# A change to a kernel

A Trainium2 kernel in Tile for eight cores. Each change is traced through the code before it is run; then its result is given, and at the end why.

## The inputs

From the reference program:

~~~python
D_MODEL = 1024
BATCH = 1
SEQ = 256
DEPTH = 1
ATT_HEADS = 8
ATT_HEAD_DIM = 64
ATT_WIDTH = ATT_HEADS * ATT_HEAD_DIM
MOBA_BLOCK = 256
MOBA_TOPK = 3
MOBA_QBLOCK = 16
ROPE_THETA = 10000.0
HGRN_HEADS = 4
HGRN_KEY_DIM = 128
HGRN_VAL_DIM = 128
HGRN_FDIM = HGRN_HEADS * HGRN_KEY_DIM
HGRN_VDIM = HGRN_HEADS * HGRN_VAL_DIM
HGRN_CHUNK = 64
N_EXPERTS = 32
TOP_K = 4
D_EXPERT = 1024
SWIGLU_LIMIT = 7.0
SWIGLU_ALPHA = 1.702
MOE_BLOCK = 128
RMS_EPS = 1e-6
NEG = -1e30
IN_WIDTHS = [ATT_WIDTH, ATT_WIDTH, ATT_WIDTH,
             HGRN_FDIM, HGRN_FDIM, HGRN_VDIM, HGRN_VDIM,
             D_MODEL, D_MODEL]
D_IN = sum(IN_WIDTHS)
IN_SPLITS = list(np.cumsum(IN_WIDTHS)[:-1].tolist())
kernel_name = 'hybrid_moba_hgrn2_moe_block'
_drawn_inputs = setup_float32
def setup_float32(seed: int = 0) -> dict:
    key = jax.random.key(0)
    ks = jax.random.split(key, 16)
    f32 = jnp.float32
    nrm = lambda k, shape, s: jax.random.normal(k, shape, f32) * s
    return {
        'x': jax.random.normal(ks[0], (BATCH, SEQ, D_MODEL), f32),
        'norm1_w': 1.0 + nrm(ks[1], (DEPTH, D_MODEL), 0.02),
        'w_in': nrm(ks[2], (DEPTH, D_MODEL, D_IN), D_MODEL ** -0.5),
        'moba_up': nrm(ks[3], (DEPTH, ATT_WIDTH, D_MODEL), ATT_WIDTH ** -0.5),
        'hgrn_lb_logits': nrm(ks[4], (DEPTH + 1, HGRN_FDIM), 0.1),
        'hgrn_norm_w': 1.0 + nrm(ks[5], (DEPTH, HGRN_VDIM), 0.02),
        'hgrn_up': nrm(ks[6], (DEPTH, HGRN_VDIM, D_MODEL), HGRN_VDIM ** -0.5),
        'w_out': nrm(ks[7], (DEPTH, D_MODEL, D_MODEL), D_MODEL ** -0.5),
        'norm2_w': 1.0 + nrm(ks[8], (DEPTH, D_MODEL), 0.02),
        'router_w': nrm(ks[9], (DEPTH, D_MODEL, N_EXPERTS), D_MODEL ** -0.5),
        'router_b': nrm(ks[10], (DEPTH, N_EXPERTS), 0.01),
        'w_gate_up': nrm(ks[11], (DEPTH, N_EXPERTS, D_MODEL, 2 * D_EXPERT), D_MODEL ** -0.5),
        'b_gate_up': nrm(ks[12], (DEPTH, N_EXPERTS, 2 * D_EXPERT), 0.01),
        'w_down': nrm(ks[13], (DEPTH, N_EXPERTS, D_EXPERT, D_MODEL), D_EXPERT ** -0.5),
        'b_down': nrm(ks[14], (DEPTH, N_EXPERTS, D_MODEL), 0.01),
        'final_norm_w': 1.0 + nrm(ks[15], (D_MODEL,), 0.02),
    }
def setup_float32(seed=0):
    import zlib
    import numpy as np
    out = dict(_drawn_inputs(seed))
    spreads = {}
    factors = {'hgrn_lb_logits': 3.13,
     'hgrn_norm_w': 2.697,
     'b_gate_up': 8.0,
     'b_down': 8.0,
     'final_norm_w': 2.867}
    for name, (base, spread) in spreads.items():
        noise = np.random.default_rng([zlib.crc32(name.encode()), seed]).standard_normal(out[name].shape)
        drawn = base * np.exp(spread * noise) if base else spread * noise
        out[name] = __import__('jax').numpy.asarray(drawn.astype(out[name].dtype))
    for name, factor in factors.items():
        out[name] = (out[name] * factor).astype(out[name].dtype)
    return out
def setup_inputs():
    return {k: jnp.asarray(v).astype(jnp.bfloat16) for k, v in setup_float32(0).items()}
~~~

## The kernel

This version passes the check below. Parts that the changes do not touch are left out, as marked.

~~~python
import numpy as np
import concourse.bass as bass
from concourse import mybir
from contextlib import ExitStack
from concourse.kernels.custom_comms.operand import DstId, remote_transfer
from concourse.libnrt import PhysicalAddress, TRN2_NUM_CORES_PER_NODE, get_dma_mask_from_physical, logical_to_physical_core_id
E8 = ("core_a", "core_b", "hbm")
E4 = ("core_b", "hbm")
BF = mybir.dt.bfloat16
FP = mybir.dt.float16
F32 = mybir.dt.float32
ACT = mybir.ActivationFunctionType
ALU = mybir.AluOpType
AX = mybir.AxisListType
EPS = 1e-6
RING = 8
EXTRA = (2, 0)
QUEUED = 6144
ENGINES = 16
CROSS_ENGINES = 8
BIG = 1e19
OV_ENGINES = (
    mybir.EngineType.PE, mybir.EngineType.DVE, mybir.EngineType.Activation, mybir.EngineType.Pool, mybir.EngineType.SP
)
CAP = 64
def input_shard_spec():
    return {
        "w_gate_up": (None, E8, None, None),
        "b_gate_up": (None, E8, None),
        "w_down": (None, E8, None, None),
        "moba_up": (None, None, E4),
        "hgrn_up": (None, None, E4),
        "w_out": (None, E4, "core_a"),
    }
def _tables():
    p = np.arange(128)
    tb = np.concatenate(
        [(p % 64 // 16)[:, None] == np.arange(4)[None, :], (p % 16)[:, None] == np.arange(16)[None, :]], axis=1
    )
    inv = 10000.0 ** (-(np.arange(32, dtype=np.float64) * 2.0 / 64))
    pos = np.arange(256, dtype=np.float64)
    ang = (pos[:, None].astype(np.float32) * inv[None, :].astype(np.float32)).astype(np.float64)
    cs = np.stack([np.cos(ang), np.sin(ang)], axis=1)
    cs = cs.reshape(2, 128, 2, 32).transpose(1, 2, 0, 3).reshape(128, 128)
    import ml_dtypes
    return tb.astype(ml_dtypes.bfloat16), np.ascontiguousarray(cs.astype(np.float32))
def _sends(arm, members):
    rank = arm.logical % 8
    out = []
    for member in members(rank):
        phys = logical_to_physical_core_id(arm.logical - rank + member, arm.node_id_4, trn_type="TRN2")
        out.append((PhysicalAddress.from_phys(phys), get_dma_mask_from_physical(arm.pa.phys, phys)))
    return rank, out
def kernel(tc, ins, outs):
    nc = tc.nc
    tbl, cst_np = _tables()
    tbl_d = nc.inline_tensor(tbl, name="ktables")
    cs_d = nc.inline_tensor(cst_np, name="kcossin")
    groups = [list(range(8))]
    with ExitStack() as es:
        pool = es.enter_context(tc.sbuf_pool(name="main", bufs=1))
        wpool = es.enter_context(tc.sbuf_pool(name="wts", bufs=1))
        nc.scalar.add_instruction(
            mybir.InstLoadActFuncSet(
                name=nc.get_next_instruction_name(), engine=mybir.EngineType.Activation, ins=[], outs=[], act_func_set_id=6
            )
        )
        pid = nc.partition_id()
        half = pid // 4
        quad = pid % 4
        pair = quad // 2
        side_r = pid % 2
        pid_v = pid
        def T(shape, dt, name, bufs=1, tag=None):
            return pool.tile(shape, dt, name=name, tag=tag or name, bufs=bufs)
        eps_t = T([128, 1], F32, "eps_t")
        nc.vector.memset(eps_t[:], EPS)
        one_t = T([128, 1], F32, "one_t")
        nc.vector.memset(one_t[:], 1.0)
        x_sb = T([128, 2, 1024], BF, "x_sb")
        for a in range(2):
            nc.sync.dma_start(out=x_sb[:, a], in_=ins["x"][0, 128 * a : 128 * a + 128])
        cs = T([128, 2, 2, 32], F32, "cs")
        rw8 = T([128, 8, 32], BF, "rw8")
        nc.scalar.dma_start(out=rw8[:], in_=ins["router_w"][0].rearrange("(p j) e -> p j e", j=8))
        sv = T([8, 128], BF, "sv")
        nc.gpsimd.dma_start(out=sv[:], in_=ins["norm1_w"][0].rearrange("(k p) -> k p", p=128))
        ct = T([128, 20], BF, "ct")
        nc.gpsimd.dma_start(out=ct[:], in_=tbl_d[:, :])
        onesb = T([128, 128], BF, "onesb")
        nc.vector.memset(onesb[:], 1.0)
        zerob = T([128, 128], BF, "zerob")
        nc.vector.memset(zerob[:], 0.0)
        Kd = T([128, 8, 256], BF, "Kd")
        nc.vector.memset(Kd[:], 0.0)
        AT = T([128, 384], FP, "AT")
        nc.vector.memset(AT[:], 0.0)
        def triangle(name, src, fill, sign, op):
            t = T([128, 128], BF, name)
            nc.gpsimd.affine_select(
                out=t[:], in_=src[:], pattern=[[sign, 128]], compare_op=op, fill=fill, base=0, channel_multiplier=-sign
            )
            return t[:]
        identb = triangle("identb", onesb, 0.0, 1, ALU.is_equal)
        lbr = T([2, 128], BF, "lbr")
        nc.gpsimd.dma_start(out=lbr[:], in_=ins["hgrn_lb_logits"][:, bass.ds(quad * 128, 128)])
        triub = triangle("triub", onesb, 0.0, 1, ALU.is_ge)
        striub = triangle("striub", onesb, 0.0, 1, ALU.is_gt)
        negb = triangle("negb", zerob, -1e30, -1, ALU.is_ge)
        selx = T([128, 2, 32], BF, "selx")
        nc.gpsimd.memset(selx[:], 0.0)
        gm4, place = ct[:, 0:4], ct[:, 4:20]
        identf = T([128, 128], F32, "identf")
        nc.gpsimd.tensor_copy(identf[:], identb)
        iotah = T([128, 64], FP, "iotah")
        nc.gpsimd.iota(iotah[:], pattern=[[1, 64]], base=1, channel_multiplier=0, allow_small_or_imprecise_dtypes=True)
        if CAP < 64:
            nc.gpsimd.memset(iotah[:, CAP:], -1.0)
        blkb = T([128, 128], BF, "blkb")
        nc.gpsimd.memset(blkb[:], 0.0)
        for h in range(2):
            ps_ = slice(64 * h, 64 * h + 64)
            nc.gpsimd.tensor_copy(
                blkb[ps_, ps_].rearrange("p (g q) -> p g q", g=4), place[ps_].unsqueeze(1).to_broadcast([64, 4, 16])
            )
        blkf = T([128, 128], F32, "blkf")
        nc.gpsimd.tensor_copy(blkf[:], blkb[:])
        sel_t = T([128, 2, 32], BF, "sel_t")
        nc.gpsimd.memset(sel_t[:], 0.0)
        for a in range(2):
            nc.gpsimd.tensor_copy(sel_t[:, a, 16 * a : 16 * a + 16], place)
        selb = sel_t[:]
        mask16 = T([128, 384], mybir.dt.uint16, "mask16")
        nc.gpsimd.tensor_copy(mask16[:, 0:128], triub)
        nc.gpsimd.tensor_copy(mask16[:, 128:256], onesb[:])
        nc.gpsimd.tensor_copy(mask16[:, 256:384], triub)
        w = ins["w_in"][0].rearrange("(k p) c -> p k c", p=128)
        wg_t, wd_t, wdma = {}, {}, []
        def push(out, in_):
            i = nc.sync.dma_start(out=out, in_=in_)
            ahead, n = 0, len(wdma)
            while n and ahead < QUEUED:
                n -= 1
                ahead += wdma[n][1]
            if n:
                tc.add_manual_dep(
                    i.ins,
                    wdma[n - 1][0].ins.name,
                    mybir.DependencyInfo(mybir.DependencyClass.Sync, mybir.DependencyReason.DATA),
                    reason="stream depth",
                )
            wdma.append((i, int(np.prod(out.shape[1:])) * 2))
        wo = T([128, 2, 512], BF, "wo")
        push(wo[:], ins["w_out"][0].rearrange("(k p) c -> p k c", p=128))
        wt = T([128, 8, 2, 256], BF, "wt")
        for g in range(2):
            lo = half * 1536 + side_r * 512 + pair * 256 + g * 1024
            for k in (0, 4):
                push(wt[:, k : k + 4, g, :], w[:, k : k + 4, bass.ds(lo, 256)])
        nc.sync.dma_start(out=cs[:].rearrange("p c a d -> p (c a d)"), in_=cs_d[:, :])
        nw_row = T([1, 128], BF, "nw_row")
        nc.sync.dma_start(out=nw_row[:], in_=ins["hgrn_norm_w"][0:1, bass.ds(quad * 128, 128)])
        wgt = T([128, 8, 256], BF, "wgt")
        for k in (0, 4):
            push(wgt[:, k : k + 4], w[:, k : k + 4, bass.ds(pid * 256 + 3584, 256)])
        up = T([128, 4, 256], BF, "up")
        with tc.If(half < 1) as side:
            nc.sync.dma_start(out=up[:], in_=ins["moba_up"][0].rearrange("(r p) c -> p r c", p=128))
        with side.Else():
            nc.sync.dma_start(out=up[:], in_=ins["hgrn_up"][0].rearrange("(r p) c -> p r c", p=128))
        def stream_g(e, c):
            if (e, c) == EXTRA:
                g = T([128, 8, 512], BF, f"wg{e}_{c}", tag="wt")
            else:
                g = wpool.tile([128, 8, 512], BF, name=f"wg{e}_{c}", tag="wg", bufs=RING)
            s = ins["w_gate_up"][0, e].rearrange("(k p) c -> p k c", p=128)[:, :, 512 * c : 512 * c + 512]
            if e < 2:
                for k in range(0, 8, 2):
                    push(g[:, k : k + 2], s[:, k : k + 2])
            elif e == 3:
                for k in (0, 4):
                    push(g[:, k : k + 4], s[:, k : k + 4])
            else:
                push(g[:], s)
            wg_t[e, c] = g
        def stream_d(e, c):
            if (e, c) == EXTRA:
                d = T([128, 2, 1024], BF, f"wd{e}_{c}", tag="wgt")
            else:
                d = wpool.tile([128, 2, 1024], BF, name=f"wd{e}_{c}", tag="wd", bufs=RING)
            s = ins["w_down"][0, e, 256 * c : 256 * c + 256, :].rearrange("(k p) c -> p k c", p=128)
            if e < 2:
                for k in range(2):
                    push(d[:, k], s[:, k])
            else:
                push(d[:], s)
            wd_t[e, c] = d
        def stream_dcol(e, q):
            d = wpool.tile([128, 8, 256], BF, name=f"wdc{e}_{q}", tag="wd", bufs=RING)
            s = ins["w_down"][0, e, :, 256 * q : 256 * q + 256].rearrange("(k p) c -> p k c", p=128)
            if q < 3:
                push(d[:], s)
            else:
                push(d[:, 0:6], s[:, 0:6])
                push(d[:, 6:8], s[:, 6:8])
            wd_t[e, q] = d
        identh = T([128, 128], FP, "identh")
        nc.vector.tensor_copy(identh[:], identb)
        mine = T([128, 256], FP, "mine")
        mix2 = T([128, 2, 256], FP, "mix2")
        snd = [T([128, 2, 128], FP, f"snd{g}") for g in range(2)]
        ex = [T([128, 2, 2, 128], FP, f"ex{g}") for g in range(2)]
        ev1 = T([128, 4, 256], FP, "ev1")
        rc1 = T([128, 2, 512], FP, "rc1")
        ev2 = T([128, 2, 1024], FP, "ev2")
        evw = T([128, 2, 32], FP, "evw")
        rc2 = T([128, 2, 1024], FP, "rc2")
        ev3 = T([128, 2, 1024], BF, "ev3")
        cc = es.enter_context(
            tc.collective(
                replica_groups=groups, sems=14, shared_outs=[mix2[:], ex[0][:], ex[1][:], ev1[:], rc1[:], ev2[:], evw[:], rc2[:], ev3[:]]
            )
        )
        s_ag1, s_rs1, s_ag2, s_agw = cc.sems[:4]
        s_rs2, s_ag3, s_ex = cc.sems[4:6], cc.sems[6:10], cc.sems[10:12]
        s_sent, s_mix = cc.sems[12:14]
        psa = es.enter_context(tc.psum_pool(name="psA", bufs=1))
        def P(shape, dt, name, tag="big", bufs=6):
            return psa.tile(shape, dt, name=name, tag=tag, bufs=bufs)
        def PT(shape, dt, name):
            return P(shape, dt, name, "t", 2)
        def rstd_of(out, ssum, scale, tmp):
            nc.scalar.activation(tmp, ssum, ACT.Ln, bias=eps_t[0 : tmp.shape[0]], scale=scale)
            nc.scalar.activation(out, tmp, ACT.Exp, scale=-0.5)
# ... lines 235 to 261 left out
        def sig_parts(z, shape, nm):
            e = T(shape, F32, f"sp_{nm}e")
            l = T(shape, F32, f"sp_{nm}l")
            s = T(shape, F32, f"sp_{nm}s")
            nc.scalar.activation(e[:], z, ACT.Exp, scale=-1.0)
            nc.vector.tensor_scalar_min(e[:], e[:], BIG)
            nc.scalar.activation(l[:], e[:], ACT.Ln, bias=one_t[:])
            nc.scalar.activation(s[:], l[:], ACT.Exp, scale=-1.0)
            return e, l, s
        def projN(g, lo, nm):
            ps = P([128, 2, 128], F32, nm)
            for a in range(2):
                for k in range(8):
                    nc.tensor.matmul(
                        ps[:, a], hT[:, k, 128 * a : 128 * a + 128], wt[:, k, g, bass.ds(lo, 128)],
                        start=(k == 0), stop=(k == 7),
                    )
            return ps
# ... lines 280 to 298 left out
        n2row = T([4, 2, 256], BF, "n2row")
        nc.gpsimd.dma_start(out=n2row[:, 0, :], in_=ins["norm2_w"][0].rearrange("(g d) -> g d", g=4))
        nc.gpsimd.dma_start(out=n2row[:, 1, :], in_=ins["final_norm_w"].rearrange("(g d) -> g d", g=4))
        bd = T([128, 256], BF, "bd")
        nc.gpsimd.dma_start(out=bd[:], in_=ins["b_down"][0].rearrange("e (g f) -> (e g) f", g=4))
        every4 = T([128, 516], BF, "every4")
        nc.gpsimd.affine_select(
            out=every4[:], in_=onesb[:, 0:1].to_broadcast([128, 516]), pattern=[[1, 516]], compare_op=ALU.is_equal,
            fill=0.0, base=-3, channel_multiplier=-4,
        )
        rb = T([1, 32], BF, "rb")
        nc.gpsimd.dma_start(out=rb[:], in_=ins["router_b"][0:1])
        bg2 = T([32, 256], BF, "bg2")
        bview = ins["b_gate_up"][0].rearrange("e (m y) -> (e m) y", y=256)
        nc.gpsimd.dma_start(out=bg2[:], in_=bview)
        for g in range(2):
            cc.wait_inc(s_ex[g], ENGINES - g * CROSS_ENGINES, acquire=[ex[g][:]])
        gt_ps = [P([128, 256], F32, f"gt_ps{g}") for g in range(2)]
        def gates(ks):
            for g in range(2):
                for k in ks:
                    nc.tensor.matmul(
                        gt_ps[g][:], wgt[:, k, 128 * g : 128 * g + 128], hT[:, k, :], start=(k == 0), stop=(k == 7)
                    )
# ... lines 323 to 387 left out
        def turned(j, nm):
            tp = P([128, 256], FP, nm)
            for a in range(2):
                nc.tensor.transpose(tp[:, 128 * a : 128 * a + 128], ex[0][:, j, a], identh[:])
            return tp
        def hgrn():
# ... lines 394 to 438 left out
            for i in range(8):
                eng = nc.gpsimd if i in (6, 7) else nc.vector
                eng.tensor_tensor(
                    Kd4[:, i, 0 : i + 1],
# ... lines 443 to 528 left out
        for a in range(2):
            nc.gpsimd.tensor_copy(selx[:, a, 16 * a : 16 * a + 16], identb[:, bass.ds(pid_v * 16, 16)])
        cc.wait_inc(s_ag1, 3 * ENGINES - CROSS_ENGINES, acquire=[ev1[:]])
        sigs = []
# ... lines 533 to 587 left out
        def tok_rstd(src, out, psx):
            j2 = T([128, 256], F32, "j2", 2)
            nc.scalar.activation(j2[:], src, ACT.Square, accum_out=s2[:, 0:1])
            nc.tensor.matmul(psx, blkf[:], s2[:, 0:1], start=True, stop=True)
            rstd_of(out, psx, 1.0 / 1024, s2[:, 1:2])
# ... lines 593 to 653 left out
        inds = T([128, 1], F32, "inds")
        nc.vector.tensor_scalar(ind[:], pm[:], float(CAP), None, ALU.is_gt, ALU.add, accum_out=inds[:])
        oh = T([128, 2, 2, 2, 64], FP, "oh")
        ohw = T([128, 4, 2, 2, 64], FP, "ohw", tag="up")
# ... lines 658 to 676 left out
                        )
                if kq:
                    nc.scalar.copy(XgT[:, ep, 4 * kq : 4 * kq + 4], ps[:])
                else:
                    nc.vector.tensor_copy(XgT[:, ep, 4 * kq : 4 * kq + 4], ps[:])
        for e in range(4):
            nc.gpsimd.tensor_tensor(
                ohw[:, e],
                oh[:, e // 2, :, e % 2, :].unsqueeze(2).to_broadcast([128, 2, 2, 64]),
                w4[:, :, e : e + 1].unsqueeze(3).to_broadcast([128, 2, 2, 64]),
                ALU.mult,
            )
        for ep in range(2):
            tpo = P([128, 4, 128], FP, "tpo")
            for e2 in range(2):
                for a in range(2):
                    nc.tensor.transpose(
                        tpo[:, 2 * e2 + a], ohw[:, 2 * ep + e2, a].rearrange("p c s -> p (c s)"), identh[:]
                    )
            nc.scalar.copy(ohT[:, 2 * ep : 2 * ep + 2].rearrange("p e a t -> p (e a t)"), tpo[:].rearrange("p j t -> p (j t)"))
        novp = PT([1, 1], F32, "novp")
        nc.tensor.matmul(novp[:], inds[:], one_t[:], start=True, stop=True)
        nov = T([1, 1], mybir.dt.int32, "nov")
        nc.vector.tensor_copy(nov[:], novp[:])
        wrm = T([128, 32, 4], FP, "wrm")
        nc.vector.tensor_tensor(
            wrm[:], gm4.unsqueeze(1).to_broadcast([128, 32, 4]), wrb[:].unsqueeze(2).to_broadcast([128, 32, 4]), ALU.mult
        )
        wrT = T([128, 128], FP, "wrT")
        tpw = PT([128, 128], FP, "tpw")
        nc.tensor.transpose(tpw[:], wrm[:].rearrange("p e g -> p (e g)"), identh[:])
        nc.vector.tensor_copy(wrT[:], tpw[:])
        bdp = P([128, 256], F32, "bdp")
        nc.tensor.matmul(bdp[:], wrT[:], bd[:], start=True, stop=True)
        x1 = T([128, 256], F32, "x1")
        nc.scalar.copy(x1[:], x1p[:])
        nc.vector.tensor_add(x1[:], x1[:], bdp[:])
        for e in range(3):
            for c in range(4):
                stream_g(e, c)
                stream_d(e, c)
        for c in range(4):
            stream_g(3, c)
        for q in range(4):
            stream_dcol(3, q)
        po = [[P([128, 512], F32, f"po{a}{hh}") for hh in range(2)] for a in range(2)]
        pd = [None, None]
        hTs = {}
        last_gu = [None]
        def gate_up(e, c):
            ep, e2 = divmod(e, 2)
            g = wg_t[e, c]
            gu = PT([128, 2, 2, 64], F32, "gu")
            for j in range(2):
                for u in range(2):
                    lo = 256 * j + u
                    for k in range(8):
                        last_gu[0] = nc.tensor.matmul(
                            gu[:, u, j],
                            g[:, k, lo : lo + 255 : 2],
                            XgT[:, ep, k, 64 * e2 : 64 * e2 + 64],
                            start=(k == 0),
                            stop=(k == 7),
                        )
            gm = T([128, 2, 64], F32, "gm", 2)
            um = T([128, 2, 64], F32, "um", 2)
            se = T([128, 2, 64], F32, "se", 2)
            sl = T([128, 2, 64], F32, "sl", 2)
            hT2 = T([128, 2, 64], FP, "hT2", 7)
            for j in range(2):
                bi = 8 * e + 2 * c + j
                nc.vector.tensor_scalar(gm[:, j], gu[:, 0, j], bc[:, 0, bi : bi + 1], 7.0, ALU.add, ALU.min)
            nc.scalar.activation(se[:], gm[:], ACT.Exp, scale=1.702)
            nc.scalar.activation(sl[:], se[:], ACT.Ln, bias=one_t[:])
            nc.scalar.activation(sl[:], sl[:], ACT.Exp, scale=-1.0)
            for j in range(2):
                bi = 8 * e + 2 * c + j
                nc.vector.tensor_scalar(um[:, j], gu[:, 1, j], bc[:, 1, bi : bi + 1], 8.0, ALU.add, ALU.min)
            nc.vector.scalar_tensor_tensor(um[:], um[:], -6.0, gm[:], ALU.max, ALU.mult)
            nc.vector.tensor_mul(um[:], um[:], se[:])
            nc.vector.tensor_mul(hT2[:], um[:], sl[:])
            hTs[e, c] = hT2
        def down(e, c):
            if c == 0:
                pd[:] = [P([128, 512], F32, f"pd{hh}") for hh in range(2)]
            for hh in range(2):
                for j in range(2):
                    nc.tensor.matmul(
                        pd[hh][64 * j : 64 * j + 64, :],
                        hTs[e, c][:, j],
                        wd_t[e, c][:, j, 512 * hh : 512 * hh + 512],
                        start=(c == 0),
                        stop=(c == 3),
                    )
        pt2 = T([128, 4, 2, 256], FP, "pt2", tag="pt1")
        def scatter(e):
            for hh in range(2):
                ys = T([128, 512], FP, f"ys{hh}")
                if hh:
                    nc.scalar.copy(ys[:], pd[hh][:])
                else:
                    nc.vector.tensor_copy(ys[:], pd[hh][:])
                for a in range(2):
                    nc.tensor.matmul(po[a][hh][:], ohT[:, e, a], ys[:], start=(e == 0), stop=(e == 2))
        NO = 256 - 64
        def overflow():
            io = T([128, 3, 64], FP, "io", tag="sp_fe")
            base = T([128, 64], FP, "iob", tag="sp_ql")
            nc.gpsimd.iota(base[:], pattern=[[1, 64]], base=1, channel_multiplier=0, allow_small_or_imprecise_dtypes=True)
            for r in range(3):
                nc.vector.tensor_scalar_add(io[:, r], base[:], float(CAP + 64 * r))
            with tc.For_i(0, 4, 1) as e:
                o1 = T([128, 2, 3, 64], FP, "o1", tag="up")
                o2 = T([128, 2, 3, 64], FP, "o2", tag="ra")
                for a in range(2):
                    nc.vector.tensor_scalar(o1[:, a], io[:], pm[:, a, bass.ds(e, 1)], None, ALU.is_equal)
                    nc.vector.tensor_scalar_mul(o2[:, a], o1[:, a], w4[:, a, bass.ds(e, 1)])
                oT = T([128, 2, 2, 128], FP, "oT", tag="rb_")
                for m, (lo, hi) in enumerate([(0, 128), (128, NO)]):
                    for a in range(2):
                        tq = PT([128, 128], FP, "tq")
                        nc.tensor.transpose(
                            tq[0 : hi - lo, :], o2[:, a].rearrange("p r s -> p (r s)")[:, lo:hi], identh[:]
                        )
                        nc.vector.tensor_copy(oT[0 : hi - lo, m, a], tq[0 : hi - lo, :])
                xo = T([128, 8, NO], FP, "xo", tag="wo")
                for k in range(8):
                    px = PT([128, NO], F32, "px")
                    for a in range(2):
                        nc.tensor.matmul(
                            px[:], ev2[:, a, 128 * k : 128 * k + 128], o1[:, a].rearrange("p r s -> p (r s)"),
                            start=(a == 0), stop=(a == 1),
                        )
                    nc.vector.tensor_copy(xo[:, k], px[:])
                ho = T([128, 8, NO], FP, "ho", tag="Kd")
                with tc.For_i(0, 4, 1) as c:
                    g = T([128, 8, 512], BF, "go", tag="wt")
                    nc.gpsimd.dma_start(
                        out=g[:],
                        in_=ins["w_gate_up"][0, bass.ds(e, 1), :, bass.ds(c * 512, 512)].rearrange("e (k p) c -> p (e k) c", p=128),
                    )
                    for j in range(2):
                        gmo = T([128, NO], F32, "gmo", tag="sp_fl")
                        umo = T([128, NO], F32, "umo", tag="sp_fs")
                        seo = T([128, NO], F32, "seo", tag="sp_qe")
                        for u in range(2):
                            pg = PT([128, NO], F32, "pg")
                            lo = 256 * j + u
                            for k in range(8):
                                nc.tensor.matmul(
                                    pg[:], g[:, k, lo : lo + 255 : 2], xo[:, k], start=(k == 0), stop=(k == 7)
                                )
                            nc.vector.tensor_scalar(
                                (umo if u else gmo)[:], pg[:], bc[:, u, bass.ds(e * 8 + c * 2 + j, 1)], 8.0 if u else 7.0, ALU.add, ALU.min
                            )
                        nc.scalar.activation(seo[:], gmo[:], ACT.Exp, scale=1.702)
                        nc.vector.scalar_tensor_tensor(umo[:], umo[:], -6.0, gmo[:], ALU.max, ALU.mult)
                        nc.vector.tensor_mul(umo[:], umo[:], seo[:])
                        nc.scalar.activation(seo[:], seo[:], ACT.Ln, bias=one_t[:])
                        nc.scalar.activation(seo[:], seo[:], ACT.Exp, scale=-1.0)
                        nc.vector.tensor_mul(ho[:, bass.ds(c * 2 + j, 1)].rearrange("p o s -> p (o s)"), umo[:], seo[:])
                for hh in range(2):
                    yos = []
                    for m, (lo, hi) in enumerate([(0, 128), (128, NO)]):
                        py = PT([128, 512], F32, "py")
                        yo = T([128, 512], FP, f"yo{m}", tag=("kf", "pt1")[m])
                        for c in range(4):
                            d = T([128, 2, 512], BF, "do", tag="wgt")
                            nc.gpsimd.dma_start(
                                out=d[:],
                                in_=ins["w_down"][
                                    0, bass.ds(e, 1), 256 * c : 256 * c + 256, 512 * hh : 512 * hh + 512
                                ].rearrange("e (k p) c -> p (e k) c", p=128),
                            )
                            for k in range(2):
                                nc.tensor.matmul(
                                    py[0 : hi - lo, :], ho[:, 2 * c + k, lo:hi], d[:, k],
                                    start=(c == 0 and k == 0), stop=(c == 3 and k == 1),
                                )
                        nc.vector.tensor_copy(yo[0 : hi - lo, :], py[0 : hi - lo, :])
                        yos.append(yo)
                    for a in range(2):
                        for m, n in enumerate([128, NO - 128]):
                            nc.tensor.matmul(po[a][hh][:], oT[0:n, m, a], yos[m][0:n, :], start=False, stop=False)
        order = [(e, c) for e in range(4) for c in range(4)]
        acc = T([128, 2, 1024], FP, "acc", tag="x_sb")
        for n in range(len(order)):
            if order[n] == (2, 3):
                n_over = nc.values_load(nov[0:1, 0:1], engines=OV_ENGINES, min_val=0, max_val=1024)
                with tc.If(n_over > 0):
                    overflow()
            gate_up(*order[n])
            if n >= 2:
                pe, pc = order[n - 2]
                if pe < 3:
                    down(pe, pc)
                    if pc == 3:
                        scatter(pe)
                        if pe == 2:
                            for hh in range(2):
                                nc.vector.tensor_copy(acc[:, 0, 512 * hh : 512 * hh + 512], po[0][hh][:])
                                nc.scalar.copy(acc[:, 1, 512 * hh : 512 * hh + 512], po[1][hh][:])
        fp = PT([128, 256], F32, "fp")
        x1mm = nc.tensor.matmul(fp[:], identf[:], x1[:], start=True, stop=False)
        tc.add_manual_dep(
            x1mm.ins, last_gu[0].ins.name,
            mybir.DependencyInfo(mybir.DependencyClass.NoSync, mybir.DependencyReason.DATA), reason="after the experts",
        )
        pq, pf3 = {}, {}
        def start3(q):
            pf3[q] = [P([128, 256], F32, f"pf{q}{a}") for a in range(2)]
            for a in range(2):
                nc.tensor.matmul(
                    pf3[q][a][:], identh[:], acc[:, a, 256 * q : 256 * q + 256], start=True, stop=False
                )
        def down3(q, ks):
            if 0 in ks:
                if q < 3:
                    pq[q] = [P([128, 256], F32, f"pq{q}")]
                else:
                    pq[q] = [P([128, 128], F32, "pq3a"), PT([128, 128], F32, "pq3b")]
            step = 256 // len(pq[q])
            for k in ks:
                for m, ps in enumerate(pq[q]):
                    nc.tensor.matmul(
                        ps[64 * (k % 2) : 64 * (k % 2) + 64, :], hTs[3, k // 2][:, k % 2],
                        wd_t[3, q][:, k, step * m : step * m + step], start=(k < 2), stop=(k > 5),
                    )
        yqs = {}
        def evacuate3(q):
            if q < 3:
                yqs[q] = [T([128, 256], FP, "yq", 2)]
                nc.vector.tensor_copy(yqs[q][0][:], pq[q][0][:])
            else:
                yqs[q] = [T([128, 128], FP, f"yq3{m}") for m in range(2)]
                nc.vector.tensor_copy(yqs[q][0][:], pq[q][0][:])
                nc.scalar.copy(yqs[q][1][:], pq[q][1][:])
        def finish3(q):
            yq = yqs[q]
            step = 256 // len(yq)
            for a in range(2):
                for m, y in enumerate(yq):
                    nc.tensor.matmul(
                        pf3[q][a][:, step * m : step * m + step], ohT[:, 3, a], y[:], start=False, stop=(m == len(yq) - 1)
                    )
            nc.vector.tensor_copy(pt2[:, q, 0], pf3[q][0][:])
            nc.scalar.copy(pt2[:, q, 1], pf3[q][1][:])
            inc = cc.remote_dma_broadcast_einops(
                rc2[:, :, 256 * q : 256 * q + 256], pt2[:, q],
                remote_sem=s_rs2[q // 3], rearrange="R (S p) a f -> S (R p) a f", local_sem=s_sent,
            )
            return inc
        incs = []
        start3(0)
        down3(0, range(8))
        for q in range(4):
            if q < 2:
                start3(q + 1)
                down3(q + 1, range(8))
                evacuate3(q)
            elif q == 2:
                start3(3)
                evacuate3(2)
                down3(3, range(6))
                down3(3, range(6, 8))
                evacuate3(3)
            incs.append(finish3(q))
        cc.wait_inc(s_rs2[0], sum(incs[:3]), acquire=[rc2[:, :, 0:768]])
        cc.wait_inc(s_rs2[1], incs[3], acquire=[rc2[:, :, 768:1024]])
        for q in range(4):
            gh, gl = divmod(q, 2)
            for a in range(2):
                nc.tensor.matmul(
                    fp[64 * a + 32 * gh : 64 * a + 32 * gh + 32, :], selb[:, gl, :],
                    rc2[:, a, 256 * q : 256 * q + 256], start=False, stop=(gl == 1),
                )
        r3 = T([128, 1], F32, "r3")
        ps_s3 = PT([128, 1], F32, "ps_s3")
        fpn = T([128, 256], F32, "fpn", 2, "j2")
        tok_rstd(fp[:], r3[:], ps_s3[:])
        nc.vector.tensor_mul(fpn[:], fp[:], nb[:, 1])
        fin = T([128, 256], BF, "fin")
        nc.vector.tensor_scalar_mul(fin[:], fpn[:], r3[:])
        pieces = [(a, g, 2) for a in range(2) for g in (0, 2)]
        incs = [
            cc.remote_dma_broadcast_einops(
                ev3[:, a, 256 * g : 256 * (g + m)].rearrange("p (g f) -> p g f", g=m),
                fin[64 * a + 16 * g : 64 * a + 16 * (g + m), :],
                remote_sem=s_ag3[n], repeat="R (g p) f -> S (R p) g f", sizes={"g": m}, local_sem=s_sent,
            )
            for n, (a, g, m) in enumerate(pieces)
        ]
        for n, (a, g, m) in enumerate(pieces):
            sl = slice(256 * g, 256 * (g + m))
            cc.wait_inc(s_ag3[n], incs[n], acquire=[ev3[:, a, sl]])
            (nc.sync, nc.scalar)[n % 2].dma_start(out=outs[0][0, 128 * a : 128 * a + 128, sl], in_=ev3[:, a, sl])
        sent = (4 + len(pieces)) * nc.gpsimd.remote_dma_broadcast_local_sem_inc
        cc.wait_inc(s_sent, sent, acquire_for_writing=[pt2[:], fin[:]], block_collective=True)
~~~

## The check

Each version is built for the chip and then run in the instruction-level simulator with its race detector on. The run must end, and the outputs must be finite and agree with the reference within bounds. A version can fail by a data race, a semaphore race, a deadlock, NaN or inf, wrong values, a read of memory that it has not written, or a refusal by the build. The simulator fills memory that was never written with NaN and refuses most reads of bytes that still belong to an earlier tile. Tile gives a tile its slot at its first write; tiles of one tag take their slots in the order in which the code first writes them, while other ready work may be reordered; a deadlock over slots is found when the kernel is built.

## Change 1, to the kernel above

~~~diff
--- before.py
+++ after.py
@@ -874,7 +874,7 @@
                         scatter(pe)
                         if pe == 2:
                             for hh in range(2):
-                                nc.vector.tensor_copy(acc[:, 0, 512 * hh : 512 * hh + 512], po[0][hh][:])
+                                nc.gpsimd.tensor_copy(acc[:, 0, 512 * hh : 512 * hh + 512], po[0][hh][:])
                                 nc.scalar.copy(acc[:, 1, 512 * hh : 512 * hh + 512], po[1][hh][:])
         fp = PT([128, 256], F32, "fp")
         x1mm = nc.tensor.matmul(fp[:], identf[:], x1[:], start=True, stop=False)
~~~

### Trace

1. The diff has one hunk, in the main loop under `if pe == 2:`. The copy of `po[0][hh][:]` into `acc[:, 0, 512 * hh : 512 * hh + 512]` moves from `nc.vector` to `nc.gpsimd`. Buffers: `acc` (SBUF, [128, 2, 1024] fp16, tag `x_sb`) and `po[0][0]`, `po[0][1]` (tag `big`, 6 bufs). Shapes, indices, semaphores and tags stay as they were.

2. When the line runs: `order` has 16 entries, and `pe, pc = order[n - 2]`.
   - n = 2 gives (0, 0), so `down(0, 0)` runs and the copy does not.
   - n = 9 gives order[7] = (1, 3), so `scatter(1)` runs; pe is 1 and the copy does not.
   - n = 13 gives order[11] = (2, 3), so `down(2, 3)` and `scatter(2)` run, then the copy with hh = 0 and hh = 1.
   - n = 14 and 15 give pe = 3 and skip the block.
   The changed instruction is therefore traced exactly twice, unconditionally, outside any `tc.If`.

3. Operand memories. The destination is `acc = T([128, 2, 1024], FP, "acc", tag="x_sb")`; `T` calls `pool.tile`, and `pool` is `tc.sbuf_pool(name="main", bufs=1)`, so it lies in SBUF. The source comes from `po = [[P([128, 512], F32, f"po{a}{hh}") ...`; `P` calls `psa.tile`, and `psa` is `tc.psum_pool(name="psA", bufs=1)`. The source is a PSUM tile of 128 partitions by 512 × 4 = 2048 bytes, one full bank.

4. May GpSimd read that source? The Trainium skill's PSUM page says GpSimd has no read or write path to PSUM, and that any GpSimd operation with a PSUM operand fails the compiler back end's BIR verifier. Both instances (hh = 0 and hh = 1) have such an operand. The rule concerns the memory, so neither the dtype pair (fp32 in, fp16 out) nor the shape changes it.

5. Could the copy be routed to another engine? The line names `nc.gpsimd`, not `nc.any`; engine choice is made for `nc.any` operations only. The instruction stays on the Pool engine with its PSUM operand.

6. Do other printed gpsimd lines read PSUM, which would put the finding in doubt? `nc.gpsimd.tensor_copy(identf[:], identb)` reads `identb`, a `T` tile. The copies into `blkb`, `blkf`, `sel_t` and `mask16` read `place`, `blkb`, `triub` and `onesb`, all SBUF. The copy into `selx` reads `identb`. `nc.gpsimd.tensor_tensor(ohw[:, e], oh..., w4...)` reads `oh`, a `T` tile; the definition of `w4` is among the omitted lines. PSUM evacuations in print, such as `nc.vector.tensor_copy(acc...)` before the change, `nc.scalar.copy(ys[:], pd[hh][:])` and `nc.vector.tensor_copy(novp)`, all go through vector or scalar. Nothing printed exempts the new line.

7. Ordering around the new copy. The writer of `po[0][hh]` is `nc.tensor.matmul(po[a][hh][:], ohT[:, e, a], ys[:], ..., stop=(e == 2))`, finished for e = 2 by `scatter(2)` just before the copy. The readers of `acc[:, 0]` are the matmuls in `start3(q)`, after the loop. Both edges are RAW dependencies on tiles, and Tile places the waits whichever engine does the copy. The slot of `x_sb` is taken at the first write in either form, and the two `acc` halves are disjoint. No race or slot cycle follows from the change.

8. Values: if the copy could execute, it would cast fp32 to fp16 as the vector one did, into the same bytes. The `overflow()` path adds into `po` at n = 11 (order[11] = (2, 3)), ahead of the copy at n = 13, so that order is unchanged too.

9. Weighing: the operand fault in step 4 is certain on every schedule, since the instruction is traced unconditionally, and it is met at build time before any simulated cycle. Races, values and slots (steps 7 and 8) give no competing fault. Should the refusal be raised only at the simulator's engine model, it would still be an illegal operand for the engine. The forecast is that the build refuses the kernel, because a GpSimd `tensor_copy` names a PSUM source.

Verdict before the run: the build refuses it (chance of passing: 2 in 100).

### Result

The version was refused by the build.

~~~text
ValueError: I-3444 (InstTensorCopy): ins[0], tensor 'po00_2446', is in PSUM, which the Pool engine (nc.gpsimd) cannot read or write, and the compiler refuses it. Issue this instruction on nc.vector or nc.scalar, or give it a tensor in SBUF
~~~

## Trying a fix

Step 4 found it: `ins[0]`, tensor `po00_2446`, is `po[0][0]`, the source of the changed copy at hh = 0. The repair needs a reader with a PSUM path; `nc.scalar` has one and keeps the copy off `nc.vector`. No other printed Pool line reads PSUM.

~~~diff
--- before.py
+++ after.py
@@ -875,5 +875,5 @@
                         if pe == 2:
                             for hh in range(2):
-                                nc.gpsimd.tensor_copy(acc[:, 0, 512 * hh : 512 * hh + 512], po[0][hh][:])
+                                nc.scalar.copy(acc[:, 0, 512 * hh : 512 * hh + 512], po[0][hh][:])
                                 nc.scalar.copy(acc[:, 1, 512 * hh : 512 * hh + 512], po[1][hh][:])
         fp = PT([128, 256], F32, "fp")
~~~

The line becomes the twin of the copy into `acc[:, 1]`, which passes from PSUM fp32 to SBUF fp16 on the Scalar engine. No tile, tag or semaphore is added, so the space totals and slots stand. The four copies follow `scatter(2)` and precede `start3`, with waits placed by Tile. The remaining risk is a changed schedule exposing something in the left-out lines, which is small. Chance of passing: 96 in 100.

The patched version passed the check.

The run confirms that the Scalar engine may do this copy within the check; the patched version was not run on a chip. The patch cures the fault and adds no order by hand. It gives up the change's use of Pool, and all four copies now share the Scalar engine. "No other printed Pool line reads PSUM" rests partly on left-out lines: those defining `w4` and the inputs of the `Kd4` line. The pass bears it out, and no other place needs mending.

## Why change 1 failed

The deciding rule is that the Pool engine can neither read nor write PSUM; the message states it, and so does the Trainium skill's PSUM page. The fault is in the source alone, since `acc` is in SBUF. Before the change the same source and destination were legal because the line ran on `nc.vector`, and VectorE may read PSUM, as ScalarE may.

On a chip. The build refuses this version, so no program exists and nothing reaches a chip.

The trace in hindsight. The forecast was right, by the right cause. Steps 3 and 4 decided it, and both hold. Recounted, with four chunks per expert 2 * 4 + 3 = 11, so step 8's n = 11 for the overflow and step 2's n = 13 for the copy both hold. The result settles that the refusal comes at build time, which step 9 left slightly open. The patched version changes only the engine of that copy and passes, which agrees with steps 7 and 8 that order, slots and values give no second fault.

To carry over. When an instruction is moved to `nc.gpsimd`, trace each operand, read or written, to the pool that made it: a tile from a `psum_pool` is refused by the build, while vector and scalar may read it.
